# A change to a kernel

A Trainium2 kernel in Tile for eight cores. Each change is traced through the code before it is run; then its result is given, and at the end why.

## The inputs

From the reference program:

~~~python
D_MODEL = 1024
BATCH = 1
SEQ = 512
DEPTH = 1
N_HEADS_A = 8
HEAD_DIM = 64
Q_RANK = 256
KV_RANK = 128
N_IDX_HEADS = 8
IDX_DIM = 64
TOPK_MAX = 256
Q_BLOCK = 128
REL_BUCKETS = 32
REL_MAX_DIST = 128
CONV_CH = 256
CONV_WIDTH = 3
N_MEM = 256
N_MEM_HEADS = 4
MIX_A = N_HEADS_A * HEAD_DIM
MIX_C = N_MEM_HEADS * HEAD_DIM
MIX_WIDTH = MIX_A + CONV_CH + MIX_C
IN_SIZES = (Q_RANK, KV_RANK, IDX_DIM, N_IDX_HEADS, CONV_CH, CONV_CH, CONV_CH, MIX_C)
IN_COLS = Q_RANK + KV_RANK + IDX_DIM + N_IDX_HEADS + 3 * CONV_CH + MIX_C
N_EXPERTS = 64
N_GROUPS = 8
TOPK_GROUPS = 4
TOP_K = 8
D_EXPERT = 256
ROUTED_SCALE = 2.5
MOE_BLOCK = 256
ALPHA = (2.0 * DEPTH) ** 0.25
BETA = (8.0 * DEPTH) ** -0.25
LN_EPS = 1e-5
RMS_EPS = 1e-6
kernel_name = 'hybrid_dsa_shortconv_memxattn_moe_deepnorm'
_drawn_inputs = setup_float32
def setup_float32(seed: int = 0) -> dict:
    key = jax.random.key(0)
    ks = iter(jax.random.split(key, 32))
    L = DEPTH
    def nrm(shape, fan_in, scale=1.0):
        return jax.random.normal(next(ks), shape, jnp.float32) * (scale * fan_in ** -0.5)
    def gain(shape):
        return 1.0 + 0.05 * jax.random.normal(next(ks), shape, jnp.float32)
    def small(shape, s):
        return s * jax.random.normal(next(ks), shape, jnp.float32)
    return {
        'x': jax.random.normal(next(ks), (BATCH, SEQ, D_MODEL), jnp.float32),
        'mem': jax.random.normal(next(ks), (BATCH, N_MEM, D_MODEL), jnp.float32),
        'w_in': nrm((L, D_MODEL, IN_COLS), D_MODEL),
        'q_norm_g': gain((L, Q_RANK)),
        'kv_norm_g': gain((L, KV_RANK)),
        'w_uq': nrm((L, Q_RANK, N_HEADS_A, HEAD_DIM), Q_RANK),
        'w_uk': nrm((L, KV_RANK, N_HEADS_A, HEAD_DIM), KV_RANK),
        'w_uv': nrm((L, KV_RANK, N_HEADS_A, HEAD_DIM), KV_RANK, BETA),
        'w_qidx': nrm((L, Q_RANK, N_IDX_HEADS, IDX_DIM), Q_RANK),
        'rel_bias': small((REL_BUCKETS, N_HEADS_A), 0.5),
        'conv_w': nrm((L, CONV_WIDTH, CONV_CH), CONV_WIDTH),
        'w_mem_k': nrm((L, D_MODEL, MIX_C), D_MODEL),
        'w_mem_v': nrm((L, D_MODEL, MIX_C), D_MODEL, BETA),
        'w_out': nrm((L, MIX_WIDTH, D_MODEL), MIX_WIDTH, BETA),
        'ln1_g': gain((L, D_MODEL)),
        'ln1_b': small((L, D_MODEL), 0.02),
        'w_router': nrm((L, D_MODEL, N_EXPERTS), D_MODEL),
        'router_bias': small((L, N_EXPERTS), 0.01),
        'w_e_gate': nrm((L, N_EXPERTS, D_MODEL, D_EXPERT), D_MODEL),
        'w_e_up': nrm((L, N_EXPERTS, D_MODEL, D_EXPERT), D_MODEL),
        'w_e_down': nrm((L, N_EXPERTS, D_EXPERT, D_MODEL), D_EXPERT, BETA),
        'w_s_gate': nrm((L, D_MODEL, D_EXPERT), D_MODEL),
        'w_s_up': nrm((L, D_MODEL, D_EXPERT), D_MODEL),
        'w_s_down': nrm((L, D_EXPERT, D_MODEL), D_EXPERT, BETA),
        'ln2_g': gain((L, D_MODEL)),
        'ln2_b': small((L, D_MODEL), 0.02),
    }
def setup_float32(seed=0):
    import zlib
    import numpy as np
    out = dict(_drawn_inputs(seed))
    spreads = {}
    factors = {'kv_norm_g': 3.637, 'ln2_b': 2.812}
    for name, (base, spread) in spreads.items():
        noise = np.random.default_rng([zlib.crc32(name.encode()), seed]).standard_normal(out[name].shape)
        drawn = base * np.exp(spread * noise) if base else spread * noise
        out[name] = jnp.asarray(drawn.astype(out[name].dtype))
    for name, factor in factors.items():
        out[name] = (out[name] * factor).astype(out[name].dtype)
    return out
def setup_inputs():
    return {k: jnp.asarray(v).astype(jnp.bfloat16) for k, v in setup_float32(0).items()}
~~~

## The kernel

This version passes the check below. Parts that the changes do not touch are left out, as marked.

~~~python
import math
import numpy as np
import ml_dtypes
import concourse.bass as bass
from concourse import mybir
from concourse.kernels.custom_comms.mesh import tile_mesh_einops_device
BF = mybir.dt.bfloat16
F32 = mybir.dt.float32
FR = mybir.dt.float32r
U32 = mybir.dt.uint32
ACT = mybir.ActivationFunctionType
OP = mybir.AluOpType
AX = mybir.AxisListType
GROUPS = [list(range(8))]
ALPHA = 2.0 ** 0.25
NEG = -1.0e30
CAP = 96
def input_shard_spec():
    A = ("core_a", "core_b", "hbm")
    return {
        "x": (None, A, None),
        "w_e_gate": (None, A, None, None),
        "w_e_up": (None, A, None, None),
        "w_e_down": (None, A, None, None),
    }
def _bf(a):
    return np.ascontiguousarray(np.asarray(a, np.float32)).astype(ml_dtypes.bfloat16)
def _bucket_onehot():
    n = np.arange(512)
    nf = np.maximum(n.astype(np.float32), np.float32(1.0))
    large = 16 + (np.log(nf / np.float32(16)) / np.float32(math.log(8.0)) * np.float32(16)).astype(np.int32)
    large = np.minimum(large, 31)
    b = np.where(n < 16, n, large)
    oh = np.zeros((32, 512), np.float32)
    for i in range(512):
        oh[b[511 - i], i] = 1.0
    return oh
def kernel(tc, ins, outs):
    nc = tc.nc
    out = outs[0]
    I = ins
    eye = np.eye(128, dtype=np.float32)
    def const(name, arr):
        return nc.inline_tensor(arr, name=name)
    fl = np.zeros((128, 128), np.float32)
# ... lines 46 to 57 left out
    cm = np.tile(tiny[None], (64, 1))
# ... lines 59 to 70 left out
    c_iotas = const("c_iotas", _bf(np.tile(np.arange(CAP)[None], (64, 1))))
# ... lines 72 to 76 left out
    c_late = const("c_late", _bf(np.concatenate([triu_, info.reshape(128, 128), np.tile(np.arange(CAP)[None], (128, 1)), selm.reshape(128, 256)], 1)))
    NLATE = 128 + 128 + CAP + 256
    tbias = nc.dram_tensor("tbias_scratch", [8, 1024], BF)
    xall = nc.dram_tensor("xall_scratch", [512, 1024], BF)
    part = nc.dram_tensor("part_scratch", [640, 1024], BF)
# ... lines 82 to 84 left out
    with es:
        wp = es.enter_context(tc.sbuf_pool(name="wp", bufs=1))
        cp = es.enter_context(tc.sbuf_pool(name="cp", bufs=1))
        pb = es.enter_context(tc.psum_pool(name="pb", bufs=1))
        def ps(tag, shape, dt=F32, bufs=1):
            return pb.tile(shape, dt, name=tag, tag=tag, bufs=bufs)
        def after(dma, ins):
            tc.add_manual_dep(dma.ins, ins.ins.name, mybir.DependencyInfo(mybir.DependencyClass.Sync, mybir.DependencyReason.DATA), reason="prefetch behind the exchange")
        x_sb = cp.tile([64, 1024], BF, name="x_sb")
        nc.sync.dma_start(out=x_sb[:], in_=I["x"][0])
        id2 = cp.tile([128, 256], BF, name="id2")
# ... lines 96 to 98 left out
        winf = wp.tile([128, 12288], BF, name="winf", tag="A")
# ... lines 100 to 105 left out
        early = cp.tile([128, 320], BF, name="early")
        nc.sync.dma_start(out=early[:], in_=c_early[:, :])
        ident, flip, i2 = early[:, 0:128], early[:, 128:256], early[:, 256:320]
        gkv = cp.tile([128, 1], BF, name="gkv")
        nc.scalar.dma_start(out=gkv[:], in_=I["kv_norm_g"][0].rearrange("(p k) -> p k", k=1))
        gq = cp.tile([128, 2], BF, name="gq")
        nc.scalar.dma_start(out=gq[:], in_=I["q_norm_g"][0].rearrange("(k p) -> p k", p=128))
        relb = cp.tile([32, 8], BF, name="relb")
        nc.gpsimd.dma_start(out=relb[:], in_=I["rel_bias"][:, :])
        oh = ap_.tile([32, 512], BF, name="oh")
        nc.gpsimd.dma_start(out=oh[:], in_=c_oh[:, :])
        wqidx = ap_.tile([128, 2, 512], BF, name="wqidx")
        nc.sync.dma_start(out=wqidx[:], in_=I["w_qidx"][0].rearrange("(k p) h d -> p k (h d)", p=128))
        cmk = ap_.tile([64, 512], BF, name="cmk")
        nc.sync.dma_start(out=cmk[:], in_=c_cmask[:, bass.ds(448 - pid * 64, 512)])
        wuq = ap_.tile([128, 2, 512], BF, name="wuq")
        nc.sync.dma_start(out=wuq[:], in_=I["w_uq"][0].rearrange("(k p) h d -> p k (h d)", p=128))
        wuk = ap_.tile([128, 512], BF, name="wuk")
        nc.sync.dma_start(out=wuk[:], in_=I["w_uk"][0].rearrange("c h d -> c (h d)"))
        eps6 = cp.tile([128, 1], F32, name="eps6")
        nc.vector.memset(eps6[:], 1e-6)
        ones32 = cp.tile([128, 128], F32, name="ones32")
        nc.vector.memset(ones32[:], 1.0)
        tbl = cp.tile([128, 1], F32, name="tbl")
        nc.scalar.activation(tbl[:], eps6[:], ACT.Sqrt)
        mhalf = cp.tile([128, 1], F32, name="mhalf")
        nc.vector.memset(mhalf[:], -0.5)
        mone = cp.tile([128, 2], F32, name="mone")
        nc.vector.memset(mone[:], -1.0)
        zw = cp.tile([128, 512], BF, name="zw")
        nc.vector.memset(zw[:], 0.0)
        def warm(n, tag, dep=None, lhs=None, rhs=None):
            pw_ = ps(tag, [128, 512])
            for _ in range(n):
                m = nc.tensor.matmul(pw_[:], zw[:, 0:128] if lhs is None else lhs, zw[:] if rhs is None else rhs, start=True, stop=True)
                if dep is not None:
                    after(m, dep)
        warm(6, "b3")
        xT = cp.tile([128, 8, 128], BF, name="xT")
# ... lines 145 to 153 left out
        gqf = cp.tile([128, 2], F32, name="gqf")
        nc.vector.tensor_copy(gqf[:], gq[:])
        gkvf = cp.tile([128, 1], F32, name="gkvf")
        nc.vector.tensor_copy(gkvf[:], gkv[:])
        def proj(dst, c0, c1):
            for k in range(8):
                m = nc.tensor.matmul(dst, win[:, k, c0:c1], xT[:, k, 0:64], start=(k == 0), stop=(k == 7))
            return m
        p_kv = ps("s0", [128, 64])
        proj(p_kv[:], 256, 384)
        sq = ap_.tile([128, 3, 64], F32, name="sq")
# ... lines 165 to 174 left out
        payf = cp.tile([128, 128], F32, name="pay")
        pay = payf[:].bitcast(BF)
        rst = ap_.tile([128, 2, 64], F32, name="rst")
        nc.scalar.activation(rst[:, 1, :], p_ss[:], ACT.Sqrt, bias=eps6[:], scale=1.0 / 128)
        nc.vector.reciprocal(rst[:, 1, :], rst[:, 1, :])
        gate = nc.vector.scalar_tensor_tensor(payf[:, 0:64], p_kv[:], gkvf[:], rst[:, 1, :], op0=OP.mult, op1=OP.mult)
# ... lines 181 to 183 left out
        all1f = ap_.tile([128, 8, 128], F32, name="all1")
# ... lines 185 to 190 left out
        cqh = ap_.tile([128, 2, 64], BF, name="cqh")
        cql = ap_.tile([128, 2, 64], BF, name="cql")
# ... lines 193 to 197 left out
        q1 = ap_.tile([128, 4, 2, 64], BF, name="q1")
# ... lines 199 to 217 left out
        rcol = ap_.tile([128, 1], F32, name="rcol")
        nc.scalar.activation(rst[:, 0, :], p_s2[:], ACT.Sqrt, bias=eps6[:], scale=1.0 / 256)
        nc.scalar.activation(rcol[:], p_s3[:], ACT.Sqrt, bias=eps6[:], scale=1.0 / 256)
        wcol = ap_.tile([128, 4], F32, name="wcol")
# ... lines 222 to 224 left out
        wsel = ap_.tile([128, 2, 4, 64], BF, name="wsel")
# ... lines 226 to 228 left out
        ckb = ap_.tile([128, 512], BF, name="ckb")
        nc.gpsimd.tensor_copy(ckb[:].rearrange("p (a b) -> p a b", a=8), all1f[:, :, 0:64])
        ckl = ap_.tile([128, 512], BF, name="ckl")
        nc.gpsimd.tensor_tensor(ckl[:].rearrange("p (a b) -> p a b", a=8), all1f[:, :, 0:64], ckb[:].rearrange("p (a b) -> p a b", a=8), op=OP.subtract)
        rh = ap_.tile([128, 4, 512], BF, name="rh", tag="rh")
        rl = ap_.tile([128, 4, 512], BF, name="rl", tag="rl")
# ... lines 235 to 249 left out
        for j in range(4):
            for w, src in ((0, rh), (1, rh), (0, rl)):
                for h in range(2):
                    nc.tensor.matmul(p_sc[h][64 * h:64 * h + 64, :], wsel[:, w, j, :], src[:, j, 256 * h:256 * h + 256], start=False, stop=(j == 3 and src is rl))
        score = ap_.tile([128, 256], F32, name="score")
        nc.scalar.activation(score[0:64, :], p_sc[0][0:64, :], ACT.Copy, scale=rcol[0:64, :])
        score_done = nc.vector.tensor_scalar(score[64:128, :], p_sc[1][64:128, :], rcol[64:128, :], None, op0=OP.mult)
        tb = ap_.tile([8, 1024], BF, name="tb", tag="tb")
        nc.gpsimd.memset(tb[:, 512:1024], NEG)
        p_tb = ps("s3", [8, 512])
        with tc.issue_after(score_done.ins):
            nc.tensor.matmul(p_tb[:], relb[:], oh[:], start=True, stop=True)
        nc.scalar.copy(tb[:, 0:512], p_tb[:])
        pid_v = nc.gpsimd.partition_id()
        flight = []
        def bulk(out, in_, dep=None, limit=1600000):
            d = nc.sync.dma_start(out=out, in_=in_)
            after(d, dep or gate)
            n = 2 * math.prod(out.shape)
            left = limit - n
            for e, m in reversed(flight):
                left -= m
                if left < 0:
                    after(d, e)
                    break
            flight.append((d, n))
        cw = ap_.tile([128, 2, 3], BF, name="cw")
        for k in range(2):
            bulk(cw[:, k, :], I["conv_w"][0].rearrange("j (k p) -> p k j", p=128)[:, k, :])
        cwf = ap_.tile([128, 2, 3], F32, name="cwf")
        nc.gpsimd.tensor_copy(cwf[:], cw[:])
        bigb = wp.tile([128, 8192], BF, name="bigb", tag="B")
        memt = bigb[:, 0:2048].rearrange("p (a d) -> p a d", a=2)
        bulk(memt, I["mem"][0].rearrange("(a p) d -> p a d", p=128))
        wmk = bigb[:, 2048:4096].rearrange("p (k c) -> p k c", k=8)
        bulk(wmk, I["w_mem_k"][0].rearrange("(p k) c -> p k c", k=8))
        for h in range(4):
            bulk(win[:, 2 * h:2 * h + 2, 512:1480], win_d[:, 2 * h:2 * h + 2, 512:1480])
        wmv = bigb[:, 4096:6144].rearrange("p (k c) -> p k c", k=8)
        bulk(wmv, I["w_mem_v"][0].rearrange("(p k) c -> p k c", k=8))
        bulk(tbias[:, :], tb[:])
        mT = bigb[:, 6144:8192].rearrange("p (k c) -> p k c", k=8)
        xr = ap_.tile([128, 512], BF, name="xr")
        for h in range(2):
            bulk(xr[64 * h:64 * h + 64, :], I["x"][0][:, 512 * h:512 * h + 512])
        swap_ = cp.tile([128, 256], F32, name="swap")
        bulk(swap_[:], c_swap[:, :])
        swap, pair = swap_[:, 0:128], swap_[:, 128:256]
        bsk = ap_.tile([128, 4, 512], BF, name="bsk")
        for h in range(2):
            v = tbias[h:h + 1, bass.ds(448 - pid * 64, 512)]
            bulk(bsk[64 * h:64 * h + 64, :, :], bass.AP(v.tensor, v.offset, [[1, 64], [2048, 4], [1, 512]]))
        wuv = ap_.tile([128, 512], BF, name="wuv")
        bulk(wuv[:], I["w_uv"][0].rearrange("c h d -> c (h d)"))
        wout = ap_.tile([128, 8, 1024], BF, name="wout")
        wout_d = I["w_out"][0].rearrange("(k p) c -> p k c", p=128)
        for h in (2, 3, 0, 1):
            bulk(wout[:, 2 * h:2 * h + 2, :], wout_d[:, 2 * h:2 * h + 2, :])
        gbn = cp.tile([128, 2, 512], BF, name="gbn")
        for n, v in enumerate((I["ln1_g"][0], I["ln1_b"][0])):
            for h in range(2):
                bulk(gbn[64 * h:64 * h + 64, n, :], v[512 * h:512 * h + 512].partition_broadcast(64))
        wr = cp.tile([128, 8, 64], BF, name="wr")
        bulk(wr[:], I["w_router"][0].rearrange("(k p) c -> p k c", p=128))
        gb1 = cp.tile([128, 2, 8], BF, name="gb1")
        bulk(gb1[:, 0, :], I["ln1_g"][0].rearrange("(k p) -> p k", p=128))
        bulk(gb1[:, 1, :], I["ln1_b"][0].rearrange("(k p) -> p k", p=128))
        rb = cp.tile([64, 64], BF, name="rb")
        bulk(rb[:], I["router_bias"][0].partition_broadcast(64))
        late = cp.tile([128, NLATE], BF, name="late")
        bulk(late[:], c_late[:, :])
        triu = late[:, 0:128]
        info_t = late[:, 128:256].rearrange("p (a b c) -> p a b c", a=4, b=8)
        iotas = late[:, 256:256 + CAP]
        selt = late[:, 256 + CAP:NLATE].rearrange("p (a b) -> p a b", a=4)
        slotc = cp.tile([128, 2], F32, name="slotc")
        bulk(slotc[:], c_slot[:, :])
        zt = ap_.tile([128, 256], BF, name="zt")
        nc.gpsimd.memset(zt[:], 0.0)
        wg, wu, wd = [None] * 8, [None] * 8, [None] * 8
        def load_expert(e, w, dep=None, limit=1600000):
            wg[e] = w[:, 0:2048].rearrange("p (k h) -> p k h", k=8)
            wu[e] = w[:, 2048:4096].rearrange("p (k h) -> p k h", k=8)
            wd[e] = w[:, 4096:6144].rearrange("p (c d) -> p c d", c=2)
            bulk(wg[e], I["w_e_gate"][0, e].rearrange("(p k) h -> p k h", k=8), dep, limit)
            bulk(wu[e], I["w_e_up"][0, e].rearrange("(p k) h -> p k h", k=8), dep, limit)
            bulk(wd[e], I["w_e_down"][0, e].rearrange("(c p) d -> p c d", p=128), dep, limit)
        for a in range(4):
            bulk(part[128 * a:128 * a + 128, :].rearrange("p (c f) -> p c f", c=4), zt[:].unsqueeze(1).to_broadcast([128, 4, 256]))
        wsh = wp.tile([128, 6144], BF, name="wsh")
        wsg = wsh[:, 0:2048].rearrange("p (k h) -> p k h", k=8)
        wsu = wsh[:, 2048:4096].rearrange("p (k h) -> p k h", k=8)
        wsd = wsh[:, 4096:6144].rearrange("p (c d) -> p c d", c=2)
        wes = [wp.tile([128, 6144], BF, name="we%d" % e) for e in range(4)]
        load_expert(0, wes[0][:])
        bulk(wsg.rearrange("p (a k) h -> p a k h", a=2), I["w_s_gate"][0].rearrange("(a p k) h -> p a k h", a=2, k=4))
        bulk(wsu.rearrange("p (a k) h -> p a k h", a=2), I["w_s_up"][0].rearrange("(a p k) h -> p a k h", a=2, k=4))
        bulk(wsd, I["w_s_down"][0].rearrange("(c p) d -> p c d", p=128))
        load_expert(1, wes[1][:])
        tc.no_sync_barrier()
        left = ap_.tile([128, 256], F32, name="left")
        mine = ap_.tile([128, 128], F32, name="mine")
        rounds = []
        for it in range(16):
            m8 = mine[:, 8 * it:8 * it + 8]
            src = score if it == 0 else left
            rounds.append(nc.vector.max(out=m8, in_=src[:]))
            if it < 15:
                nc.vector.match_replace(out=left[:], in_to_replace=m8, in_values=src[:], imm_value=-3.0e38)
        p_q = ps("s1", [128, 4, 64])
        for j in range(4):
            for n, (k, t) in enumerate([(0, cqh), (1, cqh), (0, cql), (1, cql)]):
                nc.tensor.matmul(p_q[:, j, :], wuq[:, k, 128 * j:128 * j + 128], t[:, k, :], start=(n == 0), stop=(n == 3))
        qf = ap_.tile([128, 4, 64], F32, name="qf", tag="qt", bufs=1)
        nc.scalar.activation(qf[:], p_q[:], ACT.Copy, scale=0.125)
        qh = ap_.tile([128, 4, 64], BF, name="qh")
        nc.gpsimd.tensor_copy(qh[:], qf[:])
        ql = ap_.tile([128, 4, 64], BF, name="ql")
# ... lines 368 to 371 left out
        wukT = ap_.tile([128, 4, 128], BF, name="wukT")
        nc.scalar.copy(wukT[:], p_ut[:])
        qlat = ap_.tile([128, 4, 2, 64], FR, name="qlat")
        for h2 in range(2):
            p_ql = ps("s%d" % (1 + 2 * h2), [128, 4, 64])
            r = slice(64 * h2, 64 * h2 + 64)
            for j in range(4):
                nc.tensor.matmul(p_ql[:, j, :], wukT[r, j, :], qh[r, j, :], start=True, stop=False)
                nc.tensor.matmul(p_ql[:, j, :], wukT[r, j, :], ql[r, j, :], start=False, stop=True)
            qt = ap_.tile([128, 4, 64], F32, name="qt", tag="qt", bufs=1)
            nc.scalar.copy(qt[:], p_ql[:])
            nc.gpsimd.tensor_tensor(qlat[:, :, h2, :], qt[:], rst[:, 0, :].unsqueeze(1).to_broadcast([128, 4, 64]), op=OP.mult)
        warm(2, "b3")
        y = ap_.tile([128, 8, 2, 64], BF, name="y")
        for g in range(2):
# ... lines 387 to 390 left out
            nc.scalar.copy(mT[:, 4 * g:4 * g + 4, :], p[:])
        warm(3, "b3")
        p_r = ps("s3", [128, 8, 64])
        for c in range(8):
            pr_done = proj(p_r[:, c, :], 456 + 128 * c, 456 + 128 * c + 128)
        rest = ap_.tile([128, 8, 64], F32, name="rest")
        rest_done = nc.scalar.copy(rest[:], p_r[:])
        u = ap_.tile([128, 2, 66], F32, name="u")
        nc.gpsimd.tensor_tensor(u[:, :, 2:66], rest[:, 2:4, :], rest[:, 4:6, :], op=OP.mult)
        uh = ap_.tile([128, 4], F32, name="uh")
        nc.gpsimd.tensor_copy(uh[:].rearrange("p (a b) -> p a b", a=2), u[:, :, 64:66])
        halo = ap_.tile([128, 9, 4], F32, name="halo")
        nc.vector.memset(halo[:, 0, :], 0.0)
        tile_mesh_einops_device(tc, halo[:, 1:9, :], uh[:], repeat="R p f -> S p R f", replica_groups=GROUPS)
        qm = ap_.tile([128, 2, 64], BF, name="qm")
        qm_done = nc.scalar.activation(qm[:], rest[:, 6:8, :], ACT.Copy, scale=0.125)
        with tc.issue_after(qm_done.ins):
            nc.scalar.activation(tbl[:], score[:, 0:1], ACT.Exp, scale=0.0)
        ckr = ap_.tile([128, 512], FR, name="ckr")
        nc.scalar.copy(ckr[:].rearrange("p (a b) -> p a b", a=8), all1f[:, :, 0:64])
        with tc.issue_after(pr_done.ins):
            kT = ap_.tile([128, 2, 256], BF, name="kT")
# ... lines 413 to 417 left out
            vm = ap_.tile([128, 2, 256], BF, name="vm")
# ... lines 419 to 423 left out
        pm = ap_.tile([128, 2, 256], BF, name="pm")
        mx = ap_.tile([128, 2], F32, name="mx")
        sm = ap_.tile([128, 2], F32, name="sm")
# ... lines 427 to 432 left out
        yb = ap_.tile([128, 2, 2, 64], F32, name="yb")
# ... lines 434 to 441 left out
        xa = ap_.tile([128, 512], F32, name="xa", tag="xa")
        with tc.issue_after(conv_done.ins):
            nc.gpsimd.tensor_scalar(xa[:], xr[:], ALPHA, None, op0=OP.mult)
        p_out = ps("s2", [128, 512])
        def out_proj(cs):
            for c in cs:
                for n in range(2):
                    for h in range(2):
                        m = nc.tensor.matmul(p_out[64 * h:64 * h + 64, :], y[:, c, n, :], wout[:, c, 512 * h:512 * h + 512], start=(c == 4 and n == 0), stop=(c == 3 and n == 1))
            return m
        with tc.issue_after(conv_done.ins):
            wrf = ap_.tile([128, 8, 64], F32, name="wrf", tag="rlo", bufs=1)
            nc.gpsimd.tensor_tensor(wrf[:], wr[:], gb1[:, 0, :].unsqueeze(2).to_broadcast([128, 8, 64]), op=OP.mult)
            wrg = cp.tile([128, 2, 8, 64], BF, name="wrg")
            nc.gpsimd.tensor_copy(wrg[:, 0, :, :], wrf[:])
            nc.gpsimd.tensor_tensor(wrg[:, 1, :, :], wrf[:], wrg[:, 0, :, :], op=OP.subtract)
        pe_ = ap_.tile([128, 4, 512], BF, name="pe_", tag="rh")
        nmx = ap_.tile([128, 4], F32, name="nmx")
        sma = ap_.tile([128, 4], F32, name="sma")
# ... lines 461 to 465 left out
        with tc.issue_after(pre_done.ins):
            p_ot = ps("s0", [128, 128])
            nc.tensor.matmul(p_ot[:], swap, mine[:], start=True, stop=True)
            cand = ap_.tile([128, 129], F32, name="cand")
# ... lines 470 to 472 left out
            thr = ap_.tile([128, 1], F32, name="thr")
            nc.vector.tensor_reduce(thr[:], cand[:], axis=AX.X, op=OP.max)
            mneg = ap_.tile([128, 256], BF, name="mneg")
            nc.vector.tensor_scalar(mneg[:], score[:], thr[:], NEG, op0=OP.is_lt, op1=OP.mult)
        for j in range(4):
# ... lines 478 to 483 left out
            norm_done = nc.vector.tensor_scalar(pe_[:, j, :], pe_[:, j, :], sma[:, j:j + 1], None, op0=OP.mult)
        with tc.issue_after(logit_done.ins):
            pr45 = out_proj((4, 5))
        with tc.issue_after(pr45.ins):
# ... lines 488 to 490 left out
            ckt = ap_.tile([128, 2, 4, 128], BF, name="ckt")
# ... lines 492 to 495 left out
            nc.scalar.copy(ckt[:, 1, :, :], p_ct[:])
        with tc.issue_after(nmx_done.ins):
            nc.vector.tensor_reduce(mx[:], p_ml[:], axis=AX.X, op=OP.max, negate=True)
        for c in range(2):
          with tc.issue_after(exp_done.ins):
            nc.scalar.activation(pm[:, c, :], p_ml[:, c, :], ACT.Exp, bias=mx[:, c:c + 1], accum_out=sm[:, c:c + 1])
        with tc.issue_after(norm_done.ins):
            nc.vector.reciprocal(sm[:], sm[:])
        for c in range(2):
            nc.gpsimd.tensor_scalar(pm[:, c, :], pm[:, c, :], sm[:, c:c + 1], None, op0=OP.mult)
        pT = ap_.tile([128, 4, 512], BF, name="pT", tag="rl")
        for t in range(4):
            p = ps("b%d" % t, [128, 4, 128], BF)
            for j in range(4):
                with tc.issue_after(pr45.ins):
                    nc.tensor.transpose(p[:, j, :], pe_[:, j, 128 * t:128 * t + 128], ident)
            if t % 2:
# ... lines 513 to 516 left out
        for t in range(4):
            for n in range(2):
                av_done = nc.tensor.matmul(p_av[:].rearrange("p a b c -> p (a b c)"), ckt[:, n, t, :], pT[:, t, :], start=(t == 0 and n == 0), stop=(t == 3 and n == 1))
        with tc.issue_after(av_done.ins):
            warm(3, "b3")
            p = ps("b0", [128, 2, 2, 128], BF)
            for a in range(2):
                for c in range(2):
                    nc.tensor.transpose(p[:, a, c, :], pm[:, c, 128 * a:128 * a + 128], ident)
            pmT = ap_.tile([128, 2, 2, 128], BF, name="pmT")
# ... lines 527 to 534 left out
            ycf = ap_.tile([128, 2, 64], F32, name="ycf")
            nc.scalar.copy(ycf[:], p[:])
            yc_done = nc.gpsimd.tensor_tensor(y[:, 6:8, 1, :], ycf[:], y[:, 6:8, 0, :], op=OP.subtract)
        olh = ap_.tile([128, 4, 2, 64], BF, name="olh")
        nc.scalar.copy(olh[:], p_av[:])
        oll = ap_.tile([128, 4, 2, 64], BF, name="oll")
        nc.vector.tensor_tensor(oll[:].rearrange("p a b c -> p (a b c)"), p_av[:].rearrange("p a b c -> p (a b c)"), olh[:].rearrange("p a b c -> p (a b c)"), op=OP.subtract)
        p = ps("s1", [128, 4, 64])
        for j in range(4):
            for h2 in range(2):
                hd = (2 * j + h2) * 64
                nc.tensor.matmul(p[64 * h2:64 * h2 + 64, j, :], wuv[:, hd:hd + 64], olh[:, j, h2, :], start=True, stop=False)
                nc.tensor.matmul(p[64 * h2:64 * h2 + 64, j, :], wuv[:, hd:hd + 64], oll[:, j, h2, :], start=False, stop=True)
        nc.scalar.copy(y[:, 0:4, 0, :], p[:])
        nc.vector.tensor_tensor(y[:, 0:4, 1, :], p[:], y[:, 0:4, 0, :], op=OP.subtract)
        out_proj((6, 7, 0, 1, 2, 3))
        st = cp.tile([128, 8], F32, name="st")
        rr = ap_.tile([128, 512], F32, name="rr", tag="rh")
        ln_sum = nc.vector.scalar_tensor_tensor(rr[:], p_out[:], 1.0, xa[:], op0=OP.mult, op1=OP.add, accum_out=st[:, 0:1])
        rc = ap_.tile([128, 512], F32, name="rc", tag="rl")
        ln_sq = nc.scalar.activation(rc[:], rr[:], ACT.Square, accum_out=st[:, 1:2])
        p_st = ps("s1", [128, 2])
        nc.tensor.matmul(p_st[:], pair, st[:, 0:2], start=True, stop=True)
        warm(4, "b3", ln_sq)
        nc.vector.tensor_scalar(st[:, 2:3], p_st[:, 0:1], -1.0 / 1024, None, op0=OP.mult)
        nc.vector.tensor_scalar(st[:, 3:4], p_st[:, 0:1], 1.0 / 1024, None, op0=OP.mult)
        nc.vector.tensor_scalar(st[:, 4:5], p_st[:, 1:2], 1.0 / 1024, 1e-5, op0=OP.mult, op1=OP.add)
        nc.vector.scalar_tensor_tensor(st[:, 5:6], st[:, 3:4], st[:, 2:3], st[:, 4:5], op0=OP.mult, op1=OP.add)
        nc.gpsimd.tensor_tensor(st[:, 6:7], st[:, 5:6], mhalf[:], op=OP.pow)
        nc.vector.tensor_scalar(rc[:], rr[:], st[:, 2:3], None, op0=OP.add)
        xn = ap_.tile([128, 2, 512], BF, name="xn")
        xg1 = ap_.tile([128, 512], F32, name="xg1", tag="rh")
        x1h = cp.tile([128, 512], BF, name="x1h")
        nc.scalar.activation(xn[:, 0, :], rc[:], ACT.Copy, scale=st[:, 6:7])
        nc.vector.scalar_tensor_tensor(xg1[:], rc[:], st[:, 6:7], gbn[:, 0, :], op0=OP.mult, op1=OP.mult)
        nc.vector.tensor_tensor(x1h[:], xg1[:], gbn[:, 1, :], op=OP.add)
        nc.vector.scalar_tensor_tensor(xn[:, 1, :], rc[:], st[:, 6:7], xn[:, 0, :], op0=OP.mult, op1=OP.subtract)
        gall = cp.tile([64, 8, 8], BF, name="gall")
        cc_ctx = tc.collective(replica_groups=GROUPS, shared_outs=[xall[:, :], gall[:]], sems=2)
        cc = cc_ctx.__enter__()
        sem_x, sem_g = cc.sems
        inc_x = 0
        for h in range(2):
            inc_x += cc.remote_dma_broadcast_einops(xall[:, 512 * h:512 * h + 512], x1h[64 * h:64 * h + 64, :], remote_sem=sem_x, repeat="R p f -> S (R p) f")
        xnT = cp.tile([128, 2, 4, 128], BF, name="xnT")
        for n in range(2):
# ... lines 581 to 583 left out
            if n == 0:
                nc.scalar.copy(xnT[:, n, :, :], p[:])
            else:
                nc.vector.tensor_copy(xnT[:, n, :, :], p[:])
        p = ps("s0", [64, 64])
        for k in range(8):
            nc.tensor.matmul(p[:], gb1[:, 1, k:k + 1].to_broadcast([128, 64]), wr[:, k, :], start=(k == 0), stop=False)
        for a, b in ((0, 0), (0, 1), (1, 0)):
            for k in range(8):
                nc.tensor.matmul(p[:], xnT[:, a, k % 4, 64 * (k // 4):64 * (k // 4) + 64], wrg[:, b, k, :], start=False, stop=(a == 1 and k == 7))
        sg = cp.tile([64, 64], F32, name="sg")
        nc.scalar.activation(sg[:], p[:], ACT.Tanh, scale=0.5)
        nc.vector.tensor_scalar(sg[:], sg[:], 0.5, 0.5, op0=OP.mult, op1=OP.add)
        sc = cp.tile([64, 8, 8], F32, name="sc")
        scf = sc[:].rearrange("p a b -> p (a b)")
        nc.vector.tensor_tensor(scf, sg[:], rb[:], op=OP.add)
        t8 = cp.tile([64, 8, 8], F32, name="t8")
        for g in range(8):
            nc.vector.max(out=t8[:, g, :], in_=sc[:, g, :])
        gs = cp.tile([64, 8], F32, name="gs")
        nc.vector.tensor_tensor(gs[:], t8[:, :, 0], t8[:, :, 1], op=OP.add)
        gs8 = cp.tile([64, 8], F32, name="gs8")
        nc.vector.max(out=gs8[:], in_=gs[:])
        gm = cp.tile([64, 8], F32, name="gm")
        nc.vector.tensor_scalar(gm[:], gs[:], gs8[:, 3:4], NEG, op0=OP.is_lt, op1=OP.mult)
        nc.vector.tensor_tensor(sc[:], sc[:], gm[:].unsqueeze(2).to_broadcast([64, 8, 8]), op=OP.add)
        e8 = cp.tile([64, 8], F32, name="e8")
        nc.vector.max(out=e8[:], in_=scf)
        gt = cp.tile([64, 64], F32, name="gt")
        gsum = cp.tile([64, 2], F32, name="gsum")
        nc.vector.scalar_tensor_tensor(gt[:], scf, e8[:, 7:8], sg[:], op0=OP.is_ge, op1=OP.mult, accum_out=gsum[:, 0:1])
        nc.vector.reciprocal(gsum[:, 1:2], gsum[:, 0:1])
        gtb = cp.tile([64, 64], BF, name="gtb")
        gtb_done = nc.vector.tensor_scalar(gtb[:], gt[:], gsum[:, 1:2], 2.5, op0=OP.mult, op1=OP.mult)
        inc_g = cc.remote_dma_broadcast_einops(gall[:], gtb[:].rearrange("p (s e) -> p s e", s=8), remote_sem=sem_g, rearrange="R p S e -> S p R e")
        cc.wait_inc(sem_x, inc_x, acquire=[xall[:, :]])
        cc.wait_inc(sem_g, inc_g, acquire=[gall[:]])
        cc_ctx.__exit__(None, None, None)
        x1 = cp.tile([128, 512], F32, name="x1")
        nc.gpsimd.tensor_tensor(x1[:], xg1[:], gbn[:, 1, :], op=OP.add)
        es_a.close()
        mp = es.enter_context(tc.sbuf_pool(name="mp", bufs=1, reuse_waits="tile"))
        def glu(dst, pg, pu, shape, tag):
            th = mp.tile(shape, F32, name="th" + tag, tag="th" + tag, bufs=2)
            nc.scalar.activation(th[:], pg, ACT.Tanh, scale=0.5)
            nc.vector.scalar_tensor_tensor(th[:], th[:], 1.0, pg, op0=OP.add, op1=OP.mult)
            nc.vector.scalar_tensor_tensor(dst, th[:], 0.5, pu, op0=OP.mult, op1=OP.mult)
        with tc.issue_after(gtb_done.ins):
            x1T = mp.tile([128, 4, 128], BF, name="x1T")
            p = ps("b2", [128, 4, 128], BF)
            for c in range(4):
                nc.tensor.transpose(p[:, c, :], x1h[:, c::4], ident)
            nc.scalar.copy(x1T[:], p[:])
            p_g = ps("b3", [128, 2, 2, 64])
            for n, w in enumerate((wsg, wsu)):
                for c in range(2):
                    for k in range(8):
                        nc.tensor.matmul(p_g[:, n, c, :], w[:, k, 128 * c:128 * c + 128], x1T[:, k % 4, 64 * (k // 4):64 * (k // 4) + 64], start=(k == 0), stop=(k == 7))
            hs = mp.tile([128, 2, 64], BF, name="hs")
            glu(hs[:], p_g[:, 0, :, :], p_g[:, 1, :, :], [128, 2, 64], "s")
            bse = mp.tile([128, 512], F32, name="bse")
            p_sh = ps("b1", [128, 512])
            for h in range(2):
                for c in range(2):
                    nc.tensor.matmul(p_sh[64 * h:64 * h + 64, :], hs[:, c, :], wsd[:, c, 512 * h:512 * h + 512], start=(c == 0), stop=(c == 1))
        onesb = mp.tile([128, 128], BF, name="onesb")
        nc.gpsimd.memset(onesb[:], 1.0)
        g2t = mp.tile([128, 4, 8], BF, name="g2t")
        nc.scalar.copy(g2t[64:128, :, :], gall[:, 1::2, :])
        nc.vector.tensor_copy(g2t[0:64, :, :], gall[:, 0::2, :])
        msk = mp.tile([128, 4, 8], BF, name="msk")
        gdone = nc.vector.tensor_scalar(msk[:], g2t[:], 0.0, None, op0=OP.is_gt)
        p = ps("s0", [128, 4, 8])
        nc.tensor.matmul(p[:], triu, msk[:], start=True, stop=False)
        for j in range(1, 4):
            nc.tensor.matmul(p[:, j:4, :], onesb[:], msk[:, 0:4 - j, :], start=False, stop=(j == 3))
        off = mp.tile([128, 4, 8], F32, name="off")
        nc.vector.tensor_scalar(off[:], msk[:], -1024.0, 1024.0, op0=OP.mult, op1=OP.add)
        nc.scalar.copy(info_t[:, :, :, 2], g2t[:])
        rnkf = mp.tile([128, 4, 8], F32, name="rnkf")
        nc.vector.tensor_tensor(rnkf[:], off[:], p[:], op=OP.add)
        gat = {}
        def dispatch(es_, rk):
            n = len(es_)
            p_ix = ps("s%d" % (es_[0] % 2), [CAP, n, 4])
            for i, e in enumerate(es_):
                oneh = mp.tile([128, 4, CAP], BF, name="oneh", tag="oneh", bufs=3)
                for r in range(4):
                    nc.vector.tensor_scalar(oneh[:, r, :], iotas, rk[:, r, e:e + 1], None, op0=OP.is_equal)
                for r in range(4):
                    nc.tensor.matmul(p_ix[:, i, :], oneh[:, r, :], info_t[:, r, e, :], start=(r == 0), stop=False)
                    nc.tensor.matmul(p_ix[:, i, 0:1], oneh[:, r, :], info_t[:, r, e, 1:2], start=False, stop=(r == 3))
            ug = mp.tile([CAP, n], U32, name="ug", tag="ug%d" % n, bufs=4)
            nc.vector.tensor_copy(ug[:], p_ix[:, :, 0])
            f = mp.tile([CAP, n, 4], F32, name="idxf", tag="idxf%d" % n, bufs=4)
            nc.scalar.copy(f[:], p_ix[:])
            us = mp.tile([CAP, n], U32, name="us", tag="us%d" % n, bufs=4)
            fs = mp.tile([CAP, n], F32, name="idxs", tag="idxs%d" % n, bufs=4)
            nc.gpsimd.tensor_scalar(fs[:], f[:, :, 3], slotc[0:CAP, 0:1], slotc[0:CAP, 1:2], op0=OP.mult, op1=OP.add)
            nc.gpsimd.tensor_tensor(fs[:], fs[:], f[:, :, 0], op=OP.add)
            nc.gpsimd.tensor_copy(us[:], fs[:])
            res = []
            for i, e in enumerate(es_):
                x = mp.tile([CAP, 1024], BF, name="xg", tag="xg", bufs=4)
                gat[e] = nc.gpsimd.indirect_dma_start(out=x[:], out_offset=None, in_=xall[:, :], in_offset=bass.IndirectOffsetOnAxis(ap=ug[:, i:i + 1], axis=0))
                res.append((e, x, us[:, i:i + 1], f[:, i, 2:3]))
            return res
        last = {}
        def expert(e, xg, sidx, gate):
            p = ps("b%d" % (e % 2), [128, 8, CAP], BF)
            for k in range(8):
                nc.tensor.transpose(p[:, k, :], xg[:, k::8], ident[0:CAP, 0:CAP])
            xgT = mp.tile([128, 8, CAP], BF, name="xgT", tag="xgT", bufs=2)
            nc.scalar.copy(xgT[:, 0:4, :], p[:, 0:4, :])
            nc.vector.tensor_copy(xgT[:, 4:8, :], p[:, 4:8, :])
            p_g = ps("b%d" % (2 + e % 2), [128, 2, 2, CAP])
            for n, w in enumerate((wg, wu)):
                for c in range(2):
                    for k in range(8):
                        nc.tensor.matmul(p_g[:, n, c, :], w[e][:, k, 128 * c:128 * c + 128], xgT[:, k, :], start=(k == 0), stop=(k == 7))
            hT = mp.tile([128, 2, CAP], BF, name="hT", tag="hT", bufs=2)
            glu(hT[:], p_g[:, 0, :, :], p_g[:, 1, :, :], [128, 2, CAP], "e")
            ye = mp.tile([CAP, 1024], BF, name="ye", tag="ye", bufs=2)
            for h in range(2):
                p = ps("s%d" % (2 + h), [CAP, 512])
                for c in range(2):
                    nc.tensor.matmul(p[:], hT[:, c, :], wd[e][:, c, 512 * h:512 * h + 512], start=(c == 0), stop=(c == 1))
                if h == 0:
                    nc.scalar.activation(ye[:, 0:512], p[:], ACT.Copy, scale=gate)
                else:
                    nc.vector.tensor_scalar(ye[:, 512:1024], p[:], gate, None, op0=OP.mult)
            last["s"] = nc.gpsimd.indirect_dma_start(out=part[:, :], out_offset=bass.IndirectOffsetOnAxis(ap=sidx, axis=0), in_=ye[:], in_offset=None, compute_op=OP.add)
        todo = []
        for g in ([0], [1], [2, 3]):
            todo += dispatch(g, rnkf)
        with tc.issue_after(gat[1].ins):
            nc.vector.scalar_tensor_tensor(bse[:], x1[:], ALPHA, p_sh[:], op0=OP.mult, op1=OP.add)
        load_expert(2, wes[2][:], gat[1], 1100000)
        load_expert(3, wes[3][:], gat[1], 1100000)
        we4 = mp.tile([128, 6144], BF, name="we4")
        load_expert(4, we4[:], gat[1], 1100000)
        bigb = wp.tile([128, 6144], BF, name="we5", tag="B")
        load_expert(5, bigb[:], gat[3], 1100000)
        expert(*todo[0])
        todo += dispatch([4, 5], rnkf)
        expert(*todo[1])
        todo += dispatch([6, 7], rnkf)
        p_cnt = ps("s1", [128, 8])
        for r in range(4):
            nc.tensor.matmul(p_cnt[:], onesb[:], msk[:, r, :], start=(r == 0), stop=(r == 3))
        ovf = mp.tile([128, 9], F32, name="ovf")
        nc.vector.tensor_copy(ovf[:, 0:8], p_cnt[:])
        nc.vector.tensor_reduce(ovf[:, 8:9], p_cnt[:], axis=AX.X, op=OP.max)
        ovu = mp.tile([128, 9], U32, name="ovu")
        nc.vector.tensor_copy(ovu[:], ovf[:])
        winf = wp.tile([128, 12288], BF, name="we67", tag="A")
        load_expert(6, winf[:, 0:6144], gat[3], 1100000)
        load_expert(7, winf[:, 6144:12288], gat[3], 1100000)
        gb2 = cp.tile([128, 2, 512], BF, name="gb2")
        for n, v in enumerate((I["ln2_g"][0], I["ln2_b"][0])):
            for h in range(2):
                bulk(gb2[64 * h:64 * h + 64, n, :], v[512 * h:512 * h + 512].partition_broadcast(64), gat[3], 1100000)
        for t in todo[2:]:
            expert(*t)
        warm(8, "b3", last["s"])
        over = nc.values_load(ovu[0:1, 8:9], min_val=0, max_val=512)
        with tc.If(over > CAP):
            for e in range(8):
                cnt_e = nc.values_load(ovu[0:1, e:e + 1], min_val=0, max_val=512)
                for c in range(1, -(-512 // CAP)):
                    with tc.If(cnt_e > CAP * c):
                        rkc = mp.tile([128, 4, 8], F32, name="rkc", tag="rkc")
                        nc.vector.tensor_scalar(rkc[:], rnkf[:], float(-CAP * c), None, op0=OP.add)
                        for t in dispatch([e], rkc):
                            expert(*t)
        rcv = mp.tile([128, 4, 1024], BF, name="rcv")
        with tc.collective(replica_groups=GROUPS, shared_outs=[rcv[:]], sems=2) as co:
            incs = [co.remote_dma_broadcast_einops(rcv[:, :, 512 * h:512 * h + 512], part[0:512, 512 * h:512 * h + 512].rearrange("(s t) f -> s t f", t=4), remote_sem=co.sems[h], rearrange="R (S i) t f -> S (R i) t f") for h in range(2)]
            for h in range(2):
                co.wait_inc(co.sems[h], incs[h], acquire=[rcv[:, :, 512 * h:512 * h + 512]])
        st2 = mp.tile([128, 8], F32, name="st2")
        r2 = mp.tile([128, 512], F32, name="r2")
        p = ps("s0", [128, 512])
        for h in range(2):
            for t in range(4):
                nc.tensor.matmul(p[64 * h:64 * h + 64, :], selt[:, t, :], rcv[:, t, 512 * h:512 * h + 512], start=(t == 0), stop=(t == 3))
        nc.vector.scalar_tensor_tensor(r2[:], p[:], 1.0, bse[:], op0=OP.mult, op1=OP.add, accum_out=st2[:, 0:1])
        t2 = mp.tile([128, 512], F32, name="t2")
        nc.scalar.activation(t2[:], r2[:], ACT.Square, accum_out=st2[:, 1:2])
# ... lines 773 to 775 left out
        nc.vector.tensor_scalar(st2[:, 3:4], p_st[:, 0:1], 1.0 / 1024, None, op0=OP.mult)
        nc.vector.tensor_scalar(st2[:, 4:5], p_st[:, 1:2], 1.0 / 1024, 1e-5, op0=OP.mult, op1=OP.add)
        nc.vector.scalar_tensor_tensor(st2[:, 5:6], st2[:, 3:4], st2[:, 2:3], st2[:, 4:5], op0=OP.mult, op1=OP.add)
        nc.gpsimd.tensor_tensor(st2[:, 6:7], st2[:, 5:6], mhalf[:], op=OP.pow)
        nc.vector.scalar_tensor_tensor(t2[:], r2[:], st2[:, 2:3], gb2[:, 0, :], op0=OP.add, op1=OP.mult)
        ob = [mp.tile([128, 256], BF, name="ob%d" % c) for c in range(2)]
        oall = [mp.tile([128, 8, 256], BF, name="oall%d" % c) for c in range(2)]
        with tc.collective(replica_groups=GROUPS, shared_outs=[o[:] for o in oall], sems=2) as co:
            for c in range(2):
                cs = slice(256 * c, 256 * c + 256)
                nc.vector.scalar_tensor_tensor(ob[c][:], t2[:, cs], st2[:, 6:7], gb2[:, 1, cs], op0=OP.mult, op1=OP.add)
            incs = [co.remote_dma_broadcast_einops(oall[c][:], ob[c][:], remote_sem=co.sems[c], repeat="R p f -> S p R f") for c in range(2)]
            for c in range(2):
# ... lines 789 to 794 left out
~~~

## The check

Each version is built for the chip and then run in the instruction-level simulator with its race detector on. The run must end, and the outputs must be finite and agree with the reference within bounds. A version can fail by a data race, a semaphore race, a deadlock, NaN or inf, wrong values, a read of memory that it has not written, or a refusal by the build. The simulator fills memory that was never written with NaN and refuses most reads of bytes that still belong to an earlier tile. Tile gives a tile its slot at its first write; tiles of one tag take their slots in the order in which the code first writes them, while other ready work may be reordered; a deadlock over slots is found when the kernel is built. The race detector takes semaphore waits and drains, with what follows from them, as order. Queue order serves between TensorE's matmuls and transposes, except in the row-tile case below; on another engine it does not order a compute instruction's write after an earlier compute instruction's read, whatever the distance. It also counts as data races, when nothing orders them, two engines on one PSUM bank and 32-partition quadrant, reads included; two matmuls from different row tiles of one tiling mode into one bank and quadrant; and two Pool instructions in which different Q7 cores both read or both write the same 16 partitions, the cores being counted from each operand's start partition. A wait on an engine's compute instruction covers its earlier compute instructions. Most reads of SBUF or PSUM bytes last written under another tensor's name are refused, padding included.

## Change 1, to the kernel above

~~~diff
--- before.py
+++ after.py
@@ -327,15 +327,14 @@
         zt = ap_.tile([128, 256], BF, name="zt")
         nc.gpsimd.memset(zt[:], 0.0)
         wg, wu, wd = [None] * 8, [None] * 8, [None] * 8
-        def load_expert(e, w, dep=None, limit=1600000):
+        def load_expert(e, w, deps=(None, None, None), limit=1600000):
             wg[e] = w[:, 0:2048].rearrange("p (k h) -> p k h", k=8)
             wu[e] = w[:, 2048:4096].rearrange("p (k h) -> p k h", k=8)
             wd[e] = w[:, 4096:6144].rearrange("p (c d) -> p c d", c=2)
-            bulk(wg[e], I["w_e_gate"][0, e].rearrange("(p k) h -> p k h", k=8), dep, limit)
-            bulk(wu[e], I["w_e_up"][0, e].rearrange("(p k) h -> p k h", k=8), dep, limit)
-            bulk(wd[e], I["w_e_down"][0, e].rearrange("(c p) d -> p c d", p=128), dep, limit)
-        for a in range(4):
-            bulk(part[128 * a:128 * a + 128, :].rearrange("p (c f) -> p c f", c=4), zt[:].unsqueeze(1).to_broadcast([128, 4, 256]))
+            parts = ((wg[e], I["w_e_gate"][0, e].rearrange("(p k) h -> p k h", k=8)), (wu[e], I["w_e_up"][0, e].rearrange("(p k) h -> p k h", k=8)), (wd[e], I["w_e_down"][0, e].rearrange("(c p) d -> p c d", p=128)))
+            for (t, src), dep in zip(parts, deps):
+                if dep != "later":
+                    bulk(t, src, dep, limit)
         wsh = wp.tile([128, 6144], BF, name="wsh")
         wsg = wsh[:, 0:2048].rearrange("p (k h) -> p k h", k=8)
         wsu = wsh[:, 2048:4096].rearrange("p (k h) -> p k h", k=8)
@@ -346,6 +345,7 @@
         bulk(wsu.rearrange("p (a k) h -> p a k h", a=2), I["w_s_up"][0].rearrange("(a p k) h -> p a k h", a=2, k=4))
         bulk(wsd, I["w_s_down"][0].rearrange("(c p) d -> p c d", p=128))
         load_expert(1, wes[1][:])
+        load_expert(2, wes[2][:], (None, "later", "later"))
         tc.no_sync_barrier()
         left = ap_.tile([128, 256], F32, name="left")
         mine = ap_.tile([128, 128], F32, name="mine")
@@ -567,7 +567,7 @@
         x1h = cp.tile([128, 512], BF, name="x1h")
         nc.scalar.activation(xn[:, 0, :], rc[:], ACT.Copy, scale=st[:, 6:7])
         nc.vector.scalar_tensor_tensor(xg1[:], rc[:], st[:, 6:7], gbn[:, 0, :], op0=OP.mult, op1=OP.mult)
-        nc.vector.tensor_tensor(x1h[:], xg1[:], gbn[:, 1, :], op=OP.add)
+        x1h_done = nc.vector.tensor_tensor(x1h[:], xg1[:], gbn[:, 1, :], op=OP.add)
         nc.vector.scalar_tensor_tensor(xn[:, 1, :], rc[:], st[:, 6:7], xn[:, 0, :], op0=OP.mult, op1=OP.subtract)
         gall = cp.tile([64, 8, 8], BF, name="gall")
         cc_ctx = tc.collective(replica_groups=GROUPS, shared_outs=[xall[:, :], gall[:]], sems=2)
@@ -590,7 +590,7 @@
             nc.tensor.matmul(p[:], gb1[:, 1, k:k + 1].to_broadcast([128, 64]), wr[:, k, :], start=(k == 0), stop=False)
         for a, b in ((0, 0), (0, 1), (1, 0)):
             for k in range(8):
-                nc.tensor.matmul(p[:], xnT[:, a, k % 4, 64 * (k // 4):64 * (k // 4) + 64], wrg[:, b, k, :], start=False, stop=(a == 1 and k == 7))
+                rt_done = nc.tensor.matmul(p[:], xnT[:, a, k % 4, 64 * (k // 4):64 * (k // 4) + 64], wrg[:, b, k, :], start=False, stop=(a == 1 and k == 7))
         sg = cp.tile([64, 64], F32, name="sg")
         nc.scalar.activation(sg[:], p[:], ACT.Tanh, scale=0.5)
         nc.vector.tensor_scalar(sg[:], sg[:], 0.5, 0.5, op0=OP.mult, op1=OP.add)
@@ -616,6 +616,8 @@
         gtb = cp.tile([64, 64], BF, name="gtb")
         gtb_done = nc.vector.tensor_scalar(gtb[:], gt[:], gsum[:, 1:2], 2.5, op0=OP.mult, op1=OP.mult)
         inc_g = cc.remote_dma_broadcast_einops(gall[:], gtb[:].rearrange("p (s e) -> p s e", s=8), remote_sem=sem_g, rearrange="R p S e -> S p R e")
+        load_expert(2, wes[2][:], ("later", x1h_done, gtb_done), 1100000)
+        load_expert(3, wes[3][:], (gtb_done, "later", "later"), 1100000)
         cc.wait_inc(sem_x, inc_x, acquire=[xall[:, :]])
         cc.wait_inc(sem_g, inc_g, acquire=[gall[:]])
         cc_ctx.__exit__(None, None, None)
@@ -628,7 +630,7 @@
             nc.scalar.activation(th[:], pg, ACT.Tanh, scale=0.5)
             nc.vector.scalar_tensor_tensor(th[:], th[:], 1.0, pg, op0=OP.add, op1=OP.mult)
             nc.vector.scalar_tensor_tensor(dst, th[:], 0.5, pu, op0=OP.mult, op1=OP.mult)
-        with tc.issue_after(gtb_done.ins):
+        with tc.issue_after(rt_done.ins):
             x1T = mp.tile([128, 4, 128], BF, name="x1T")
             p = ps("b2", [128, 4, 128], BF)
             for c in range(4):
@@ -640,7 +642,8 @@
                     for k in range(8):
                         nc.tensor.matmul(p_g[:, n, c, :], w[:, k, 128 * c:128 * c + 128], x1T[:, k % 4, 64 * (k // 4):64 * (k // 4) + 64], start=(k == 0), stop=(k == 7))
             hs = mp.tile([128, 2, 64], BF, name="hs")
-            glu(hs[:], p_g[:, 0, :, :], p_g[:, 1, :, :], [128, 2, 64], "s")
+            with tc.issue_after(gtb_done.ins):
+                glu(hs[:], p_g[:, 0, :, :], p_g[:, 1, :, :], [128, 2, 64], "s")
             bse = mp.tile([128, 512], F32, name="bse")
             p_sh = ps("b1", [128, 512])
             for h in range(2):
@@ -689,7 +692,7 @@
                 res.append((e, x, us[:, i:i + 1], f[:, i, 2:3]))
             return res
         last = {}
-        def expert(e, xg, sidx, gate):
+        def expert(e, xg, sidx, gate, keep=False):
             p = ps("b%d" % (e % 2), [128, 8, CAP], BF)
             for k in range(8):
                 nc.tensor.transpose(p[:, k, :], xg[:, k::8], ident[0:CAP, 0:CAP])
@@ -703,6 +706,8 @@
                         nc.tensor.matmul(p_g[:, n, c, :], w[e][:, k, 128 * c:128 * c + 128], xgT[:, k, :], start=(k == 0), stop=(k == 7))
             hT = mp.tile([128, 2, CAP], BF, name="hT", tag="hT", bufs=2)
             glu(hT[:], p_g[:, 0, :, :], p_g[:, 1, :, :], [128, 2, CAP], "e")
+            if keep:
+                warm(4, "b%d" % (e % 2))
             ye = mp.tile([CAP, 1024], BF, name="ye", tag="ye", bufs=2)
             for h in range(2):
                 p = ps("s%d" % (2 + h), [CAP, 512])
@@ -718,12 +723,11 @@
             todo += dispatch(g, rnkf)
         with tc.issue_after(gat[1].ins):
             nc.vector.scalar_tensor_tensor(bse[:], x1[:], ALPHA, p_sh[:], op0=OP.mult, op1=OP.add)
-        load_expert(2, wes[2][:], gat[1], 1100000)
-        load_expert(3, wes[3][:], gat[1], 1100000)
+        load_expert(3, wes[3][:], ("later", gdone, gat[1]), 1100000)
         we4 = mp.tile([128, 6144], BF, name="we4")
-        load_expert(4, we4[:], gat[1], 1100000)
+        load_expert(4, we4[:], (gat[1],) * 3, 1100000)
         bigb = wp.tile([128, 6144], BF, name="we5", tag="B")
-        load_expert(5, bigb[:], gat[3], 1100000)
+        load_expert(5, bigb[:], (gat[3],) * 3, 1100000)
         expert(*todo[0])
         todo += dispatch([4, 5], rnkf)
         expert(*todo[1])
@@ -736,15 +740,15 @@
         nc.vector.tensor_reduce(ovf[:, 8:9], p_cnt[:], axis=AX.X, op=OP.max)
         ovu = mp.tile([128, 9], U32, name="ovu")
         nc.vector.tensor_copy(ovu[:], ovf[:])
-        winf = wp.tile([128, 12288], BF, name="we67", tag="A")
-        load_expert(6, winf[:, 0:6144], gat[3], 1100000)
-        load_expert(7, winf[:, 6144:12288], gat[3], 1100000)
         gb2 = cp.tile([128, 2, 512], BF, name="gb2")
         for n, v in enumerate((I["ln2_g"][0], I["ln2_b"][0])):
             for h in range(2):
                 bulk(gb2[64 * h:64 * h + 64, n, :], v[512 * h:512 * h + 512].partition_broadcast(64), gat[3], 1100000)
+        winf = wp.tile([128, 12288], BF, name="we67", tag="A")
+        load_expert(6, winf[:, 0:6144], (gat[3],) * 3, 1100000)
+        load_expert(7, winf[:, 6144:12288], (gat[3],) * 3, 1100000)
         for t in todo[2:]:
-            expert(*t)
+            expert(*t, keep=t[0] == 7)
         warm(8, "b3", last["s"])
         over = nc.values_load(ovu[0:1, 8:9], min_val=0, max_val=512)
         with tc.If(over > CAP):
~~~

### Trace

1. The hunks in order.
 - `load_expert` takes `deps`, one per weight part, and skips a part whose entry is `"later"`. The same hunk deletes `for a in range(4): bulk(part[128 * a:128 * a + 128, :]..., zt...)`, four DMA writes over DRAM rows 0..511 of `part`.
 - The gate part of expert 2 is loaded before `tc.no_sync_barrier()` into `wes[2][:, 0:2048]`.
 - `x1h_done` and `rt_done` name existing instructions.
 - Before `cc.wait_inc`: the up and down parts of expert 2 into `wes[2]`, and the gate part of expert 3 into `wes[3]`.
 - The shared expert is issued after `rt_done` (banks b2, b3, b1); its `glu` after `gtb_done`.
 - `expert` gains `keep`, with `warm(4, "b%d" % (e % 2))`.
 - The up and down parts of expert 3 come with `gdone` and `gat[1]`; experts 4 and 5 get three equal deps.
 - `gb2` loads move ahead of `we67`; `keep` is true for expert 7 only.

2. Expert weights: is every part loaded exactly once? Expert 0 and 1 use the default `(None, None, None)`, so three loads each. Expert 2: first call gives None for gate, second gives "later", `x1h_done`, `gtb_done`; total gate, up, down. Expert 3: `(gtb_done, "later", "later")`, then `("later", gdone, gat[1])`; total three. Experts 4 to 7 use `(gat[..],) * 3`. `None != "later"` is true, so None loads and `dep or gate` supplies the early instruction. The views in `wg[e]` are rebuilt from the same tile and columns, so nothing is read unwritten here.

3. Names before use: `gat[1]` exists after `dispatch([1])`; `gdone` is assigned at `msk`, ahead of the expert 3 call; `gtb_done` and `x1h_done` precede their uses. The loop variable `dep` in `load_expert` is local. `rt_done` ends as the 24th router matmul of its own loop (3 pairs times 8). All are bound.

4. Can the earlier loads block the SP queue in a circle? `x1h_done` and `gtb_done` are VectorE instructions. Their printed inputs come from `rr`, `gbn`, `rb` and the router, whose loads are all earlier in `bulk` order. The loads going in front of `cc.wait_inc` wait on local arithmetic, not on the received data. `gdone` does read `gall`, but its loads are written after the collective closes. The flight edges go from a later DMA to an earlier one. No cycle appears.

5. Moved shared expert: the transposes read `x1h` after `x1h_done`, through a tracked dependency. `glu` writes `th` and `hs` with tracked operands; `issue_after` adds an edge only on VectorE, so the Tanh on ScalarE may run earlier, and it reads only `p_g`. `mp` opens after `es_a.close()`; `reuse_waits="tile"` names waits per tile, though their internals are not printed. The PSUM tags b1, b2 and b3 keep the written order of first writes.

6. `keep` at expert 7: `warm(4, "b1")` writes a [128, 512] fp32 tile, 2048 bytes, one bank. The preceding b1 holder is the bf16 [128, 8, 96] transpose tile, 1536 bytes, whose last readers are the two copies into `xgT`. The `glu` is traced before the warm, and the matmuls needed `xgT` already, so the slot frees without a ring. `zw` was memset to 0.0, and each matmul has `start=True, stop=True`. Operands are both bf16 on 128 partitions. The last `warm(8, "b3", last["s"])` uses another bank.

7. `gb2` before `we67`: distinct tiles, `cp` tag against `wp` tag A. The first write of tag A's second tile still follows the earlier `winf` readers. Only the DMA order changes.

8. Now the deleted loop: who else writes `part` rows 0..511 before they are read? The printed references are the declaration `part = nc.dram_tensor("part_scratch", [640, 1024], BF)`, the scatter in `expert`, and the final `part[0:512, ...]` broadcast. The scatter is `nc.gpsimd.indirect_dma_start(out=part[:, :], ..., compute_op=OP.add)`. It reads the destination and adds; the Trainium skill's DMA page says that an accumulate reads its destination and writes it later. `zt` still gets its memset, but no printed line reads it any more.

9. Hand run of one token row, say row 0 of `part`: before any scatter the bytes are the simulator's NaN fill. The first expert that owns the token adds its `ye` row: NaN + value = NaN. Each further scatter keeps NaN. A row no local expert owns is never written and stays NaN too. So all 512 rows hold NaN on every core.

10. Does the accumulate itself get refused as an unwritten read? Rows 512..639 were not covered by the deleted loop either (4 times 128 = 512), and `us` seems built to send unused slots past the tokens, though the constant `c_slot` lies in left-out lines. The text thus suggests that adding onto such rows is tolerated when the result is not consumed, and that the NaN travels instead.

11. Onward: the broadcast copies `part[0:512]` into `rcv`; the matmul with `selt` sums products over the partitions of `rcv`. NaN times 0 is NaN, so every element of `p` is NaN. Then `r2`, both statistics, `t2`, `ob` and `oall` are NaN. No line masks it.

12. Forecast: the loads, banks and issue edges close on the lines quoted. The lost zeroing is certain on every schedule and reaches the whole output. Both an unwritten read and NaN describe it; the visible symptom is NaN in the sums, since the fill is NaN and the accumulate carries it. NaN is expected first, with a refusal of the unwritten read as the lesser possibility.

Verdict before the run: it produces NaN or inf (chance of passing: 3 in 100).

### Result

The version produced NaN or inf.

~~~text
concourse.bass_interp.WorkerFailure: Worker process crashed during simulation: 1 (exit code 1), 4 (exit code 1)
Worker 1 raised bass_rust.NonfiniteError: part_scratch has 32768 nan elements, 100%
(The other workers' errors are in this exception's `raised`, and on stderr.)
~~~

## Trying a fix

Steps 8 to 11 found this fault. Worker 1's 32768 NaN elements, 100%, of `part_scratch` equal 64 rows by 512 columns, one receiver's share of a final broadcast from `part`. Zeroing of rows 0 to 511 must return; after expert 2's gate load it keeps the weight order.

~~~diff
--- before.py
+++ after.py
@@ -347,4 +347,6 @@
         load_expert(1, wes[1][:])
         load_expert(2, wes[2][:], (None, "later", "later"))
+        for a in range(4):
+            bulk(part[128 * a:128 * a + 128, :].rearrange("p (c f) -> p c f", c=4), zt[:].unsqueeze(1).to_broadcast([128, 4, 256]))
         tc.no_sync_barrier()
         left = ap_.tile([128, 256], F32, name="left")
~~~

The four writes cover rows 0 to 511 with zeros, and the accumulating scatters, written later on the same DRAM tensor, wait for them through tracked dependencies. `zt` is still live and no SBUF is added. The writes lengthen the flight chain, whose edges all point to earlier DMAs. The remaining risk is a second fault in the moved loads, the shared expert or the extra `warm`, hidden by the NaN; the trace found none. Chance of passing: 90 in 100.

The patched version passed the check.

The run confirms that zeroing rows 0 to 511 cures the fault, and that the rest of change 1 passes with it; the patched version was not run on a chip. No hunk was tested alone. Part of the change is given up: the deleted writes return, and the up load of expert 2 now waits for the zero write with `a` equal to 1. The loop's old place before `wsh` would also serve.

## Why change 1 failed

An accumulate does not initialise its destination. By the Trainium skill's DMA page it reads the destination and writes the sum afterwards, so the first scatter into a row of `part` whose result is used needs defined bytes there. Before the change, the four `bulk` writes from `zt` supplied them, and they also covered the rows that no local expert owns.

On a chip this is harm too: the code would add expert results onto whatever the scratch held, and no printed line clears it. Actual chip values were not run.

The trace in hindsight. The forecast was right. Step 8 decided it, and step 9 carried the NaN through the add. The message names `part_scratch` itself, so the stop likely came at the final broadcast's source read, before the `selt` matmul, and step 11's chain through `p`, `r2` and `oall` was likely not reached. Step 10 rested on a guess and on the left-out `c_slot` data; the count in the message does not fit one scatter's 96 · 1024 = 98304 elements, which supports its view that the accumulate was tolerated. The patched version leaves rows 512 to 639 unzeroed and passes, which agrees with that view.

To carry over. When a change rewrites a helper and removes neighbouring lines, list each deleted write and find who else initialises those bytes. A scatter with `compute_op=OP.add` whose result is used needs its destination to hold the intended start value first, here zero, because it reads what is there.
